# A change to a kernel

A Trainium2 kernel in Tile. Each change is traced through the code before it is run; then its result is given, and at the end why.

## The inputs

From the reference program:

~~~python
D_MODEL = 1024
BATCH = 1
SEQ = 1024
DEPTH = 1
CHUNK = 64
D_MIX = D_MODEL
LRU_WIDTH = D_MIX // 4
LRU_HEADS = 4
LRU_HEAD_DIM = LRU_WIDTH // LRU_HEADS
CONV_WIDTH = 4
LRU_C = 8.0
FOX_WIDTH = D_MIX // 2
FOX_HEAD_DIM = 64
FOX_HEADS = FOX_WIDTH // FOX_HEAD_DIM
Q_BLOCK = 128
RWKV_WIDTH = D_MIX - LRU_WIDTH - FOX_WIDTH
RWKV_HEAD_DIM = 64
RWKV_HEADS = RWKV_WIDTH // RWKV_HEAD_DIM
DECAY_RANK = 32
AAA_RANK = 32
GATE_RANK = 64
N_GROUPS = 4
EXPERTS_PER_GROUP = 4
N_EXPERTS = N_GROUPS * EXPERTS_PER_GROUP
TOP_K = 2
D_EXPERT = 256
NORM_EPS = 1e-6
GN_EPS = 64e-5
LRU_COLS = 2 * LRU_WIDTH
FOX_COLS = 3 * FOX_WIDTH + FOX_HEADS
RWKV_COLS = 3 * RWKV_WIDTH + DECAY_RANK + AAA_RANK + GATE_RANK
D_IN = LRU_COLS + FOX_COLS + RWKV_COLS
kernel_name = 'hybrid_rglru_fox_rwkv7_hiermoe'
~~~

The reference program's inputs, by name, type and shape:

~~~text
x: float32 [1, 1024, 1024]
norm1_g: float32 [1, 1024]
w_in: float32 [1, 1024, 2952]
conv_w: float32 [1, 4, 256]
conv_b: float32 [1, 256]
lru_wa: float32 [1, 4, 64, 64]
lru_ba: float32 [1, 256]
lru_wx: float32 [1, 4, 64, 64]
lru_bx: float32 [1, 256]
lru_lambda: float32 [1, 256]
lru_norm_g: float32 [1, 256]
fox_fb: float32 [1, 8]
fox_qnorm_g: float32 [1, 64]
fox_knorm_g: float32 [1, 64]
fox_norm_g: float32 [1, 512]
rwkv_mu: float32 [1, 896]
rwkv_w0: float32 [1, 256]
rwkv_w2: float32 [1, 32, 256]
rwkv_a0: float32 [1, 256]
rwkv_a2: float32 [1, 32, 256]
rwkv_g2: float32 [1, 64, 256]
rwkv_kk: float32 [1, 256]
rwkv_ka: float32 [1, 256]
rwkv_rk: float32 [1, 4, 64]
rwkv_ln_g: float32 [1, 256]
rwkv_ln_b: float32 [1, 256]
w_out: float32 [1, 1024, 1024]
norm2_g: float32 [1, 1024]
router_gw: float32 [1, 1024, 4]
router_gb: float32 [1, 4]
router_ew: float32 [1, 1024, 16]
router_eb: float32 [1, 16]
exp_w_gate: float32 [1, 16, 1024, 256]
exp_w_up: float32 [1, 16, 1024, 256]
exp_w_down: float32 [1, 16, 256, 1024]
~~~

## The kernel

This version passes the check below. Parts that the changes do not touch are left out, as marked.

~~~python
import math
from contextlib import ExitStack
import numpy as np
import concourse.bass as bass
import concourse.tile as tile
from concourse import mybir
from concourse._compat import with_exitstack
F32 = mybir.dt.float32
F16 = mybir.dt.float16
BF16 = mybir.dt.bfloat16
I32 = mybir.dt.int32
AF = mybir.ActivationFunctionType
ALU = mybir.AluOpType
AX = mybir.AxisListType
PSUM = bass.MemoryType.PSUM
DRAM = bass.MemoryType.DRAM
IOA = bass.IndirectOffsetOnAxis
P = 128
S = 1024
D = 1024
NT = S // P
NK = D // P
CH = 64
NCH = S // CH
NE = 16
CAP = 192
NG = 4
ORD = [4 * (i % NG) + i // NG for i in range(NE)]
ROWS = S + NG * CAP
EPS = 1e-6
GN_EPS = 64e-5
EXPW = math.exp(-0.5)
WS = 256.0
LS = 64.0
NQ = 7
W3 = 1.6
W2 = 1.0
FMC = (((7, 0),), ((7, 1),), ((6, 0),), ((6, 1), (0, 0)), ((5, 0),), ((5, 1), (1, 0)), ((4, 0),), ((4, 1), (2, 0)), ((3, 0),))
FMT = ((2,), (4,), (0, 5), (0, 2, 7), (1, 3, 5, 7), (0, 1, 3, 5, 6))
NPS = ()
FSM = False
WC = 0.75
WT = (31.0, 28.0)
FX = (11.0, 0.5, 1e9)
W0 = 2.0
W1 = 3.0
PSPL = True
PLO = True
HPO = 3000
NEW = 6
MTI = 2
SQV = (1, 3, 5, 7)
HFO = (0,)
MK = (4, 7)
WEX = {0: 0}
LOP = 0
NEST = 5
NES2 = 0
GOE = 4
PWX = ()
PF = 3
GB = 3
OB = 4
TSC = {0: (4, 5), 2: (6, 7), 4: (8, 9), 6: (10, 11), 8: (12, 13), 10: (14, 15)}
OHB = 1
OSC = 4.0
OLG = 2
AQ0 = (0, 1)
GOH = ()
FST = 0
LST = 2
# ... lines 72 to 74 left out
RHP = 200
RPT = ((0, 5), (5, 7), (7, 8))
LGB = 1
OFP = (4, 12, 20)
OF2 = (14, 20, 24)
OHP = 200
OHP2 = 60
PSH = 12.0 * math.log(2.0)
PV = {}
# ... lines 84 to 88 left out
NPV = _c
BR = {}
# ... lines 91 to 94 left out
NBR = _c
CF = {}
_c = 0
for _n, _w in (("id", 128), ("m0", 192), ("m1", 192), ("tri", 128), ("ones", 128), ("tin", 512),
               ("hb", 128), ("b2", 2), ("si", 64), ("tokid", 8),
               ("trash", 2 * NG), ("half", 1), ("lim", 8), ("mq", 128), ("mk", 128), ("iota", 256)):
    CF[_n] = (_c, _c + _w)
    _c += _w
NCF = _c
NC0 = CF["mq"][0]
@with_exitstack
def hybrid_layer(ctx: ExitStack, tc: tile.TileContext, d, out):
    nc = tc.nc
    V, A, G, PE = nc.vector, nc.scalar, nc.gpsimd, nc.tensor
    cnt = [0]
    def T(pool, shape, dt, tag, bufs=None):
        cnt[0] += 1
        kw = {} if bufs is None else {"bufs": bufs}
        return pool.tile(shape, dt, tag=tag, name=f"{tag}_{cnt[0]}", **kw)
    def pool(name, side=None, bufs=1, **kw):
        return tc.tile_pool(name=name, bufs=bufs, side=side, reuse_waits="tile", **kw)
    cms = {}
    def opn(name, side=None):
        cms[name] = pool(name, side)
        return cms[name].__enter__()
    def cls(*names):
        for n in names:
            cms.pop(n).__exit__(None, None, None)
    def opnp(name, side=None):
        cms[name] = tc.tile_pool(name=name, bufs=1, space=PSUM, reuse_waits="tile", side=side)
        return cms[name].__enter__()
    pc = ctx.enter_context(pool("pc"))
    py = opn("py")
    psA = opnp("psA", "right")
    psH = opnp("psH")
    pd = ctx.enter_context(tc.tile_pool(name="pd", bufs=1, space=DRAM))
    pbn = [0]
    def PB():
        return T(psA, [P, 512], F32, "pb", bufs=4)
    def PB2():
        return [PB(), PB()]
    HS = (slice(0, 512), slice(512, 1024))
    wz = T(pc, [P, 512], F16, "wz")
    G.memset(wz, 0.0)
    def warm(ps, n):
        for _ in range(n):
            PE.matmul(ps[:, 0:512], wz[:, 0:P], wz, start=True, stop=True)
# ... lines 142 to 151 left out
    def wload(src):
        st = T(pw, [P, NK, P], F32, "wst", bufs=3)
        nc.sync.dma_start(st, src)
        return st
# ... lines 156 to 167 left out
    def C(n):
        return cf[:, CF[n][0]:CF[n][1]]
    def vec(n, i=0):
        return pv[:, PV[n] + i:PV[n] + i + 1]
# ... lines 172 to 174 left out
    def B(n):
        return brow[:, BR[n][0] - 1024:BR[n][1] - 1024]
    lrf = T(px, [P, 3, 256], F32, "lrf")
    nc.sync.dma_start(lrf, d["lrw"])
    lrw = T(pc, [P, 4, 256], F16, "lrw")
    A.activation(lrw[:, 0:3], lrf, AF.Copy, scale=WS)
    V.scalar_tensor_tensor(lrw[32:64, 0:2], lrf[32:64, 0:2], WS, lrw[32:64, 0:2], op0=ALU.mult, op1=ALU.subtract)
    V.scalar_tensor_tensor(lrw[64:128, 3], lrf[64:128, 2], WS, lrw[64:128, 2], op0=ALU.mult, op1=ALU.subtract)
# ... lines 183 to 193 left out
    V.tensor_copy(idb, ident)
    smask = T(pc, [P, NCH, CH], F16, "smask")
    G.memset(smask, 1.0)
    G.memset(smask[:, :, 0:1], 0.0)
# ... lines 198 to 210 left out
    yT = [None] * NK
    def split(src, hi, lo, scale=1.0, pool=False):
        if pool:
            G.tensor_scalar(src, src, scale, None, op0=ALU.mult)
            A.copy(hi, src)
            G.tensor_tensor(lo, src, hi, op=ALU.subtract)
        else:
            A.activation(hi, src, AF.Copy, scale=scale)
            V.scalar_tensor_tensor(lo, src, scale, hi, op0=ALU.mult, op1=ALU.subtract)
    def inv_sqrt(dst, src, scale, bias, tmp):
        A.activation(tmp, src, AF.Sqrt, scale=scale, bias=bias)
        V.reciprocal(dst, tmp)
    def softplus(dst, u, n, pl, pin=False):
        au = T(pl, [P, n], F32, "sp_a")
        V.tensor_scalar(au, u, -1.0, None, op0=ALU.mult)
        V.tensor_tensor(au, au, u, op=ALU.max)
# ... lines 227 to 231 left out
        V.tensor_scalar(den, e, 2.0, None, op0=ALU.add)
        V.reciprocal(den, den)
        z = T(pl, [P, n], F32, "sp_z")
        V.tensor_tensor(z, e, den, op=ALU.mult)
        z2 = T(pl, [P, n], F32, "sp_z2")
        V.tensor_tensor(z2, z, z, op=ALU.mult)
# ... lines 238 to 242 left out
        V.tensor_tensor(acc, acc, z, op=ALU.mult)
        V.tensor_scalar(den, u, 0.0, None, op0=ALU.max)
        V.tensor_tensor(dst, den, acc, op=ALU.add)
    ss = T(px, [P, NT], F32, "ss1")
    rs = T(px, [P, NT], F32, "rs1")
    for q in range(4):
# ... lines 249 to 260 left out
        for k2 in range(4):
# ... lines 262 to 267 left out
            for j in range(2):
                k = 2 * k2 + j
                tl = slice((q % 2) * 256, (q % 2) * 256 + 256)
                A.activation(hT[q // 2][:, 0, k, tl], ps[:, j * 256:(j + 1) * 256], AF.Copy, scale=vec("g1", k))
                V.scalar_tensor_tensor(hT[q // 2][:, 1, k, tl], ps[:, j * 256:(j + 1) * 256], vec("g1", k),
                                       hT[q // 2][:, 0, k, tl], op0=ALU.mult, op1=ALU.subtract)
# ... lines 274 to 282 left out
    V.tensor_scalar(p8, spl, 8.0, None, op0=ALU.mult)
# ... lines 284 to 288 left out
        split(st, w[:, 0], w[:, 1], WS)
        ps = PB2()
        for hfs in ((0,), (1,)) if i in HFO else ((0, 1),):
            for k in range(NK):
                if k in mids:
                    yield from mids[k]()
                for wi, hi in ((0, 0), (0, 1), (1, 0)):
                    for hf in hfs:
                        PE.matmul(ps[hf], w[:, wi, k, :], hT[hf][:, hi, k, :],
                                  start=(k == 0 and wi == 0 and hi == 0), stop=(k == NK - 1 and wi == 1))
                        yield 0.213
        return ps
    def shifted(ps, i, dst):
        for hf in range(2):
            A.activation(dst[:, HS[hf]], ps[hf], AF.Copy, scale=omu[:, i:i + 1])
        for lo, hi, src in ((1, 512, ps[0][:, 0:511]), (512, 513, ps[0][:, 511:512]), (513, S, ps[1][:, 0:511])):
            V.scalar_tensor_tensor(dst[:, lo:hi], src, mu2[:, i:i + 1], dst[:, lo:hi], op0=ALU.mult, op1=ALU.add)
    pr = opn("pr", "right")
    def RA():
        return T(psR, [P, 1024], F32, "ra", bufs=1)
    def RB():
        return T(psR, [P, 512], F32, "rb", bufs=2)
    def Q(shape=None, dt=F32, bufs=NQ):
        return T(pr, shape or [P, S], dt, "q4", bufs=bufs)
    kri = T(pr, [P, NCH, 3, CH], F32, "kri")
    G.tensor_copy(kri[0:64, :, 1, :], ident[0:64, 0:64].unsqueeze(1).to_broadcast([64, NCH, CH]))
    G.tensor_copy(kri[64:128, :, 2, :], ident[64:128, 64:128].unsqueeze(1).to_broadcast([64, NCH, CH]))
    zbd = [T(pr, [P, 2, CH], F32, f"zbd{i}") for i in range(2)]
    ls = T(pr, [P, 3, S], F16, "ls")
    def mm2(ps, lhsT, rhs_t, lo, hi):
        for hf in range(2):
            PE.matmul(ps[hf] if isinstance(ps, list) else ps[:, HS[hf]], lhsT, rhs_t[lo:hi, HS[hf]], start=True, stop=True)
    def c3(ap):
        return ap.rearrange("p (c t) -> p c t", c=NCH)
    def low_rank():
        ps = yield from inproj_T(0)
        lr = Q()
        shifted(ps, 0, lr)
        A.activation(lr[0:32], lr[0:32], AF.Tanh)
        A.activation(lr[64:128], lr[64:128], AF.Sigmoid)
        for j, (a, b, c) in enumerate(((0, 32, 64), (32, 64, 64), (64, 128, 0))):
            A.activation(ls[a:b, j], lr[a:b], AF.Copy, scale=LS)
            V.scalar_tensor_tensor(ls[c:c + b - a, j], lr[a:b], LS, ls[a:b, j], op0=ALU.mult, op1=ALU.subtract)
        V.tensor_copy(ls[32:64, 0], ls[0:32, 0])
        V.tensor_copy(ls[0:32, 1], ls[32:64, 1])
    def in_k(ct, res, mids={}):
        kt_ = T(pr, [P, S], F32, "kraw")
        ps = yield from inproj_T(1 + 3 * ct, mids)
        shifted(ps, 1 + 3 * ct, kt_)
        res[ct] = [kt_, None, None]
    def in_r(ct, res, mids={}):
        rt_ = T(pr, [P, S], F32, "rraw")
        ps = yield from inproj_T(2 + 3 * ct, mids)
        shifted(ps, 2 + 3 * ct, rt_)
        res[ct][1] = rt_
    def in_v(ct, res, mids={}):
        vt_ = T(pr, [P, CH + S], F32, "vt")
        G.memset(vt_[:, 0:CH], 0.0)
        ps = yield from inproj_T(3 + 3 * ct, mids)
        shifted(ps, 3 + 3 * ct, vt_[:, CH:])
        res[ct][2] = vt_
    def rwkv(ct, res):
        cs = slice(ct * P, (ct + 1) * P)
        kt_ = res[0]
        kk = Q()
        A.activation(kk, kt_, AF.Copy, scale=vec("kk", ct))
        sq = Q()
        A.activation(sq, kk, AF.Square)
        pn = RB()
        for t in range(NT):
            PE.matmul(pn[:, 2 * t:2 * t + 2], sq[:, t * P:(t + 1) * P], C("b2"), start=True, stop=True)
        rn = T(pr, [P, 16], F32, "rn")
        A.activation(rn, pn[:, 0:16], AF.Sqrt)
        V.tensor_scalar(rn, rn, 1e-12, None, op0=ALU.max)
        V.reciprocal(rn, rn)
        rnb = sq
        A.copy(rnb.rearrange("p (a b) -> p a b", b=64), rn.unsqueeze(2).to_broadcast([P, 16, 64]))
        yield W0
        ps = RA()
        mm2(ps, lrw[0:96, 0, cs], ls[:, 0], 0, 96)
        sg = Q()
        A.activation(sg, ps, AF.Sigmoid, bias=vec("w0", ct), scale=1.0 / (LS * WS))
        cum = Q()
        V.tensor_tensor_scan(cum, smask.rearrange("p c t -> p (c t)"), sg, 0.0, op0=ALU.mult, op1=ALU.add)
        yield W2
        ps = RA()
        mm2(ps, lrw[0:96, 1, cs], ls[:, 1], 0, 96)
        at = Q()
        A.activation(at, ps, AF.Sigmoid, bias=vec("a0", ct), scale=1.0 / (LS * WS))
        gin = sg
        A.activation(gin, cum, AF.Exp, scale=-EXPW)
        gl = T(pr, [P, NCH], F32, "gl")
        G.tensor_copy(gl, c3(gin)[:, :, CH - 1])
        ginv = cum
        A.activation(ginv, cum, AF.Exp, scale=EXPW)
        yield 1.6
        ps = RA()
        for t in range(NT):
            PE.transpose(ps[:, t * P:(t + 1) * P], rnb[:, t * P:(t + 1) * P], ident)
        V.tensor_tensor(kk, kk, ps, op=ALU.mult)
        yield W3
        bk = [Q([P, 8, 2, CH]) for _ in range(2)]
        V.tensor_tensor(kri[:, :, 0, 1:], c3(kk)[:, :, 1:], c3(gin)[:, :, 0:CH - 1], op=ALU.mult)
        G.tensor_copy(kri[:, :, 0, 0:1], c3(kk)[:, :, 0:1])
        V.tensor_tensor(kk, kk, at, op=ALU.mult)
        for i in range(2):
            V.tensor_tensor(bk[i][:, :, 0, :], c3(kk)[:, 8 * i:8 * i + 8], c3(ginv)[:, 8 * i:8 * i + 8], op=ALU.mult)
        A.activation(at, at, AF.Identity, scale=vec("ka", ct), bias=oka[:, ct:ct + 1])
        V.tensor_tensor(kt_, kt_, at, op=ALU.mult)
# ... lines 398 to 401 left out
        rt_ = res[1]
        V.tensor_tensor(kri[0:64, :, 2, :], c3(rt_[0:64]), c3(gin[0:64]), op=ALU.mult)
        V.tensor_tensor(kri[64:128, :, 1, :], c3(rt_[64:128]), c3(gin[64:128]), op=ALU.mult)
        V.scalar_tensor_tensor(rt_, rt_, vec("rk", ct), kt_, op0=ALU.mult, op1=ALU.mult)
        yield 13.5
        ma = T(pr, [P, NCH, 2, 3, CH], F32, "ma")
        for c2 in range(NCH // 2):
            if c2 % 2:
                ra = RA()
                banks = [ra[:, HS[h]] for h in range(2)]
            else:
                banks = [RB(), RB()]
            for i in range(2):
                c = 2 * c2 + i
                for h in range(2):
                    PE.matmul(banks[h][:, i * 192:(i + 1) * 192], bk[c // 8][64 * h:64 * h + 64, c % 8].rearrange("p a b -> p (a b)"),
                              kri[64 * h:64 * h + 64, c].rearrange("p a b -> p (a b)"), start=True, stop=True)
            for h in range(2):
                V.tensor_tensor(ma[:, 2 * c2:2 * c2 + 2, h].rearrange("p c a b -> p c (a b)"),
                                banks[h][:, 0:384].rearrange("p (c n) -> p c n", c=2),
                                C(f"m{h}").unsqueeze(1).to_broadcast([P, 2, 192]), op=ALU.mult)
            yield 0.4
        mch = ma.rearrange("p c h s t -> p (c h) s t")
        ai = Q([P, 32, 32])
        for b in range(2):
            V.transpose(ai[32 * b:32 * b + 32], mch[32 * b:32 * b + 32, :, 0, 32 * b:32 * b + 32].rearrange("p n t -> p t n"))
        A.copy(ai[64:128], ai[0:64])
        tmp_ = Q([P, 2, 16, 32])
        tm, tp = tmp_[:, 0], tmp_[:, 1]
        G.tensor_copy(tm.rearrange("p m i -> p (m i)"), C("tin"))
        for j in range(31):
            mj = j // 2 + 1
            n = 31 - j
            V.tensor_tensor(tp[:, 0:mj, 0:n], ai[:, j + 1:32, j].unsqueeze(1).to_broadcast([P, mj, n]),
                            tm[:, 0:mj, j:j + 1].to_broadcast([P, mj, n]), op=ALU.mult)
            V.tensor_tensor(tm[:, 0:mj, j + 1:32], tm[:, 0:mj, j + 1:32], tp[:, 0:mj, 0:n], op=ALU.subtract)
        t1 = T(pd, [64, 16, 2, 32], F32, "t1", bufs=2)
        for q in range(2):
            nc.sync.dma_start(t1[:, :, q, :], tm[64 * q:64 * q + 64])
        while res[2] is None:
            yield 0.1
        vt_ = res[2]
        yield 0.3
        ps = RA()
        mm2(ps, C("hb"), rt_, 0, P)
        bv = Q()
        V.tensor_tensor(bv, vt_[:, CH:], ps, op=ALU.mult)
        uv = [Q([P, 8, 2, CH]) for _ in range(2)]
        for i in range(2):
            G.memset(uv[i][0:64], 0.0)
        for c4 in range(NCH // 4):
            ps = RB()
            for i in range(4):
                c = 4 * c4 + i
                PE.transpose(ps[:, i * P:(i + 1) * P], vt_[:, c * CH:c * CH + P], ident)
            A.copy(uv[c4 // 2][64:128, 4 * (c4 % 2):4 * (c4 % 2) + 4].rearrange("p c h v -> p (c h v)"), ps[64:128, :])
            yield 0.5
        tts = [Q([64, 16, 64]) for _ in range(2)]
        for x_ in tts:
            G.memset(x_, 0.0)
        for b in range(2):
            for i in range(2):
                nc.sync.dma_start(tts[i][32 * b:32 * b + 32, :, 32 * b:32 * b + 32],
                                  t1[32 * b + 16 * i:32 * b + 16 * i + 16].rearrange("n m q i -> (m q) n i"))
        tq_ = Q([64, 32, 32])
        t11, qt = tq_[0:32], tq_
        for i in range(2):
            V.transpose(t11[:, 16 * i:16 * i + 16], tts[i][0:32, :, 0:32])
        yield WT[ct]
        ps = RA()
        for n in range(32):
            PE.matmul(ps[32:64, n * 32:(n + 1) * 32], mch[0:32, n, 0, 32:64], t11[:, n, :], start=True, stop=True)
        A.copy(qt[32:64].rearrange("p n i -> p (n i)"), ps[32:64, :])
        yield 1.5
        ps = RA()
        for n in range(32):
            PE.matmul(ps[0:32, n * 32:(n + 1) * 32], qt[32:64, n, :], tts[n // 16][32:64, n % 16, 32:64], start=True, stop=True)
        for i in range(2):
            A.activation(tts[i][0:32, :, 32:64], ps[0:32, 512 * i:512 * i + 512].rearrange("p (n i) -> p n i", n=16), AF.Copy, scale=-1.0)
        og = Q([P, NCH, CH])
        on = uv
        for z in zbd:
            G.memset(z, 0.0)
        yps = RA()
        st = T(pr, [P, 3, NCH], F32, "gnst")
        osq = T(pr, [P, 4, CH], F32, "osq", bufs=1)
        def norm4(g):
            g4 = slice(4 * g, 4 * g + 4)
            V.tensor_reduce(st[:, 0, g4], og[:, g4], axis=AX.X, op=ALU.add)
            A.activation(st[:, 1, g4], st[:, 0, g4], AF.Copy, scale=-1.0 / CH)
            V.tensor_tensor(og[:, g4], og[:, g4], st[:, 1, g4].unsqueeze(2).to_broadcast([P, 4, CH]), op=ALU.add)
            A.activation(osq, og[:, g4], AF.Square)
            V.tensor_reduce(st[:, 0, g4], osq, axis=AX.X, op=ALU.add)
            inv_sqrt(st[:, 2, g4], st[:, 0, g4], 1.0 / CH, epsb[:, 2:3], st[:, 1, g4])
            o8 = slice(4 * (g % 2), 4 * (g % 2) + 4)
            G.memset(on[g // 2][0:64, o8, 0], 0.0)
            G.memset(on[g // 2][64:128, o8, 1], 0.0)
            for h in range(2):
                os_ = slice(64 - 64 * h, 128 - 64 * h)
                V.tensor_tensor(on[g // 2][os_, o8, h, :], og[os_, g4], st[os_, 2, g4].unsqueeze(2).to_broadcast([64, 4, CH]),
                                op=ALU.mult)
        def out4(g):
            for c in range(4 * g, 4 * g + 4):
                PE.matmul(yps[:, c * CH:(c + 1) * CH], on[c // 8][:, c % 8].rearrange("p h v -> p (h v)"), C("si"),
                          start=True, stop=True)
        yield 1.5
        for c in range(NCH):
            z0, z1 = (z.rearrange("p h v -> p (h v)") for z in (zbd[c % 2], zbd[(c + 1) % 2]))
            mc, uc = ma[:, c], uv[c // 8][:, c % 8]
            p1 = RB()
            for h in range(2):
                PE.matmul(p1[0:64, h * CH:(h + 1) * CH], mc[:, h, 0, :], uc[:, h, :], start=(h == 0), stop=False,
                          skip_group_check=True)
            if c:
                yield WC
            PE.matmul(p1[0:64, 0:P], kri[:, c, 0, :], z0, start=False, stop=True, skip_group_check=True)
            npv = T(pr, [64, P], F32, "npv", bufs=2)
            V.tensor_scalar(npv, p1[0:64, 0:P], -1.0, None, op0=ALU.mult)
            yield WC
            p2 = RB()
            for h in range(2):
                PE.matmul(p2[0:64, h * CH:(h + 1) * CH], tts[c // 8][:, 2 * (c % 8) + h, :], npv[:, h * CH:(h + 1) * CH],
                          start=True, stop=True)
            V.tensor_copy(uc[0:64].rearrange("p h v -> p (h v)"), p2[0:64, 0:P])
            p3 = RB()
            PE.matmul(p3[:, 0:P], kri[:, c, 1:3, :].rearrange("p a b -> p (a b)"), z0, start=True, stop=False,
                      skip_group_check=True)
            yield WC
            for h in range(2):
                PE.matmul(p3[:, h * CH:(h + 1) * CH], mc[:, h, 1:3, :].rearrange("p a b -> p (a b)"), uc[:, h, :],
                          start=False, stop=(h == 1), skip_group_check=True)
            V.scalar_tensor_tensor(z1, p3[:, 0:P], gl[:, c:c + 1], C("hb"), op0=ALU.mult, op1=ALU.mult)
            for h in range(2):
                os_ = slice(64 - 64 * h, 128 - 64 * h)
                A.copy(og[os_, c, :], p3[os_, h * CH:(h + 1) * CH])
            if c % 4 == 3:
                norm4(c // 4)
            if c % 4 == 2 and c > 4:
                out4(c // 4 - 1)
        gps = [RB(), RB()]
        yield 6.0
        out4(3)
        yr = Q()
        for i in range(2):
            hs_ = slice(512 * i, 512 * i + 512)
            A.activation(yr[:, hs_], yps[:, hs_], AF.Identity, scale=vec("lng", ct), bias=vec("lnb", ct))
        V.tensor_tensor(yr, yr, bv, op=ALU.add)
        y = T(py, [P, 2, S], F16, f"y{6 + ct}")
        for i in range(2):
            hs_ = slice(512 * i, 512 * i + 512)
            PE.matmul(gps[i], lrw[:, 2, cs], ls[:, 2, hs_], start=True, stop=False)
            PE.matmul(gps[i], lrw[64:128, 3, cs], ls[64:128, 2, hs_], start=False, stop=True)
            V.scalar_tensor_tensor(yr[:, hs_], gps[i], 1.0 / (LS * WS), yr[:, hs_], op0=ALU.mult, op1=ALU.mult)
        yT[6 + ct] = y
        split(yr, y[:, 0], y[:, 1])
    NL = 6
    def L():
        return T(pa4, [P, S], F32, "a4", bufs=NL)
    xcs, gis, rs_, ges, hss = {}, {}, {}, {}, {}
    def lru_x(ct):
        ps = yield from inproj_T(7 + ct)
        raw = rs_[ct] = L()
        for hf in range(2):
            A.copy(raw[:, HS[hf]], ps[hf])
        xc = xcs[ct] = L()
        A.activation(xc, raw, AF.Identity, scale=cws[:, 6 + ct:7 + ct], bias=vec("cb", ct))
        for j in range(3):
            sh = 3 - j
            V.scalar_tensor_tensor(xc[:, sh:], raw[:, 0:S - sh], cws[:, 2 * j + ct:2 * j + ct + 1], xc[:, sh:],
                                   op0=ALU.mult, op1=ALU.add)
    def gate_a(ct):
        ps = PB2()
        mm2(ps, wab[:, ct], xcs[ct], 0, P)
        for hf in range(2):
            A.activation(rs_[ct][:, HS[hf]], ps[hf], AF.Sigmoid, bias=vec("ba", ct))
        yield 1.7
    def gate_b(ct):
        ps = PB2()
        mm2(ps, wxb[:, ct], xcs[ct], 0, P)
        gi = gis[ct] = L()
        for hf in range(2):
            A.activation(gi[:, HS[hf]], ps[hf], AF.Sigmoid, bias=vec("bx", ct))
        lru_scan(ct)
        yield 1.7
    def lru_scan(ct):
        xc, r, gi = xcs[ct], rs_[ct], gis[ct]
        V.tensor_tensor(gi, gi, xc, op=ALU.mult)
        tau = xc
        A.activation(tau, r, AF.Tanh, scale=p8[:, ct:ct + 1])
        A.activation(r, r, AF.Exp, scale=m8[:, ct:ct + 1])
        a2 = L()
        A.activation(a2, r, AF.Square)
        V.scalar_tensor_tensor(tau, a2, 1.0, tau, op0=ALU.add, op1=ALU.mult)
        A.activation(tau, tau, AF.Sqrt)
        V.tensor_tensor(gi, gi, tau, op=ALU.mult)
        hss[ct] = a2
        V.tensor_tensor_scan(a2, r, gi, 0.0, op0=ALU.mult, op1=ALU.add)
    def lru_out(ct):
        ps = yield from inproj_T(9 + ct)
        r = rs_[ct]
        for hf in range(2):
            A.activation(r[:, HS[hf]], ps[hf], AF.Gelu_apprx_tanh, scale=1.0 / WS)
        V.tensor_tensor(hss[ct], hss[ct], r, op=ALU.mult)
# ... lines 605 to 607 left out
    def lru_norm():
        sqs = []
        for ct in range(2):
            sq = L()
            A.activation(sq, hss[ct], AF.Square)
            sqs.append(sq)
        G.tensor_tensor(sqs[0], sqs[0], sqs[1], op=ALU.add)
        yield 0.01
        lst["sqs"] = sqs
    def lru_norm1():
        sqs = lst["sqs"]
        pn = PB()
        for t in range(NT):
            PE.matmul(pn[:, t:t + 1], sqs[0][:, t * P:(t + 1) * P], C("ones")[:, 0:1], start=True, stop=True)
        inv_sqrt(lrs, pn[:, 0:NT], 1.0 / 256, epsb[:, 0:1], ltm)
        rb = sqs[0]
        A.copy(rb.rearrange("p (t c) -> p t c", t=NT), lrs.unsqueeze(2).to_broadcast([P, NT, P]))
        yield 2.0
    def lru_norm2():
# ... lines 627 to 633 left out
        for ct in range(2):
            y = T(py, [P, 2, S], F16, f"y{ct}")
            yT[ct] = y
            A.activation(y[:, 0], hss[ct], AF.Copy, scale=vec("lg", ct))
            V.scalar_tensor_tensor(y[:, 1], hss[ct], vec("lg", ct), y[:, 0], op0=ALU.mult, op1=ALU.subtract)
        yield 0.9
# ... lines 640 to 645 left out
    V.tensor_scalar(gqk, gqk, 0.125, None, op0=ALU.mult)
    bia = T(pc, [P, NT, 8], F32, "bia")
    def attn_proj(which, hh, mids={}):
# ... lines 649 to 652 left out
        for tq in range(4):
            ps = PB()
            for ti in range(2):
# ... lines 656 to 658 left out
                for k in range(NK):
                    for hi, wi in ((0, 0), (0, 1), (1, 0)):
                        PE.matmul(ps[:, ti * 256:(ti + 1) * 256], hT[t // 4][:, hi, k, (t % 4) * P:(t % 4) * P + P],
                                  w[:, wi, k], start=(k == 0 and hi == 0 and wi == 0), stop=(k == NK - 1 and hi == 1))
                        yield 0.107
            p3 = ps.rearrange("p (n v) -> p n v", v=64)
            ns = slice(8 * (tq % 2), 8 * (tq % 2) + 8)
            rows = slice(512 * (tq // 2), 512 * (tq // 2) + 512)
            if which == 2:
                if tq % 2 == 0:
                    v1 = T(pa4, [P, 16, 129], F16, "a4", bufs=NL)
                    G.memset(v1[:, :, 64:65], 1.0)
                A.activation(v1[:, ns, 0:64], p3, AF.Copy, scale=1.0 / WS)
                V.scalar_tensor_tensor(v1[:, ns, 65:129], p3, 1.0 / WS, v1[:, ns, 0:64], op0=ALU.mult, op1=ALU.subtract)
                if tq % 2:
                    nc.sync.dma_start(vd[rows, 4 * hh:4 * hh + 4].rearrange("(t p) h c -> p t (h c)", p=P),
# ... lines 675 to 683 left out
            inv_sqrt(qss[:, 2], qss[:, 0], 1.0 / 64, epsb[:, 1:2], qss[:, 1])
            V.tensor_tensor(s3[:, ns], p3, qss[:, 2].unsqueeze(2).to_broadcast([P, 8, 64]), op=ALU.mult)
            if which == 0:
                hi, lo = dst[:, :, 0], dst[:, :, 1]
            else:
                hi, lo = dst[:, :, 1], dst[:, :, 0]
            if tq % 2:
                if which == 1:
                    G.tensor_tensor(s3, s3, gqk.unsqueeze(1).to_broadcast([P, 16, 64]), op=ALU.mult)
                A.copy(hi, s3)
                (G if PLO else V).tensor_tensor(lo, s3, hi, op=ALU.subtract)
                dd_ = qd if which == 0 else kd
# ... lines 696 to 698 left out
    def forget1():
# ... lines 700 to 711 left out
        pf3 = pf_[:, 0:128].rearrange("p (t s h) -> p t s h", s=2, h=8)
        A.copy(u3, pf3[:, :, 1])
        V.tensor_tensor(u3, u3, pf3[:, :, 0], op=ALU.add)
        V.scalar_tensor_tensor(u3, u3, -1.0 / WS, B("fb").unsqueeze(1).to_broadcast([P, NT, 8]), op0=ALU.mult, op1=ALU.subtract)
# ... lines 716 to 721 left out
        ps = PB()
# ... lines 723 to 730 left out
        V.tensor_scalar(bia, ncq, PSH, None, op0=ALU.add)
# ... lines 732 to 736 left out
    def forget3():
        cst = fst["cst"]
        pst = PB().bitcast(F16)[:, 0:S]
        for t in range(NT):
            PE.transpose(pst[0:16, t * P:(t + 1) * P], cst[:, t].rearrange("p h r -> p (h r)"), id16)
        crow = T(pa4, [16, S], F16, "crow")
        V.tensor_copy(crow, pst[0:16, :])
        nc.sync.dma_start(crd, crow)
        yield 0.5
    ins, nxt = {}, {}
    wo = [None] * 4
    def wload_o(i):
        w = wo[i] = T(pw, [P, 2, 2, D], F16, "w16", bufs=2)
        for j in range(2):
            st = T(pw, [P, D], F32, "wst", bufs=3)
            nc.sync.dma_start(st, d["wo"][i][:, j])
            split(st, w[:, 0, j], w[:, 1, j], WS)
    mxs = {}
    def fload0():
        qk = fst["qk"] = T(pa4, [P, 2, S], F16, "a4", bufs=NL)
        mxs[0] = T(pa4, [P, 2, NT], F32, "mx0")
        nc.sync.dma_start(qk[:, 0], qd[:, 0, :], transpose=True)
        nc.sync.dma_start(qk[:, 1], kd.rearrange("s h c -> s (h c)")[:, 64:192], transpose=True)
        nc.sync.dma_start(qk[64:68, 0], d["qr"][0])
        nc.sync.dma_start(qk[64:66, 1], crd[0:2, :])
        nc.sync.dma_start(qk[66:68, 1], d["qr"][1, 2:4])
        yield 0.01
    def fmax0(*cs):
        q0, k0 = fst["qk"][:, 0], fst["qk"][:, 1]
        ps, o = PB(), 0
        for qt, i in cs:
            s0, s1 = 512 * i, min((qt + 1) * P, 512 * i + 512)
            n = s1 - s0
            dg = s1 == (qt + 1) * P
            PE.matmul(ps[:, o:o + n], q0[0:68, qt * P:(qt + 1) * P], k0[0:68, s0:s1], start=True, stop=not dg)
            if dg:
                PE.matmul(ps[:, o + n - P:o + n], idb, mqb, start=False, stop=True)
            V.tensor_reduce(mxs[0][:, i, qt:qt + 1], ps[:, o:o + n], axis=AX.X, op=ALU.max)
            o += n
        yield 0.213 * o / 512
    def wo_first():
        wload_o(0)
        yield 0.01
# ... lines 780 to 805 left out
    with tc.manual_schedule(engines={mybir.EngineType.PE}):
        dn = dense()
        def dfill(t):
            while t > 0:
                c = next(dn, None)
                if c is None:
                    return
                t -= c
        for ct in range(2):
# ... lines 815 to 818 left out
            while True:
# ... lines 820 to 823 left out
                dfill(w)
    cls("psR", "pr")
    pf = opn("pf", "right")
    psF = opnp("psF")
    def FB(tag, dt=F32, bufs=1):
        t = T(psF if tag in ("s", "ob") else psM, [P, 512], F32, tag, bufs=bufs)
        return t if dt == F32 else t.bitcast(dt)
    KPL = (0, 2, 4, 6, 8, 10)
    KHV = (3, 7)
    KHP = ()
    MAXO = (0, 1, 2, 3, 4, 5, 6, 7)
    MXO, SHA, SHB, PRI = -2, 7, 9, 2
    LAG, FST = 3, 1
    FIL = (2, 2, 2, 2, 2, 2, 2, 2, 2, 2, 2, 2)
    NSB, NM, NO, NOP = 2, 2, 2, 2
    ops_, obs, pvs = {}, {}, {}
    def vload(i, j):
        nc.sync.dma_start(vst[i][j].rearrange("p t h c -> p t (h c)"),
                            vd[512 * i:512 * i + 512, 4 * j:4 * j + 4].rearrange("(t p) h c -> p t (h c)", p=P))
    def fox_pre(h, first=False):
        q3, k1, k2, ql, kh = (T(pf, [P, S], F16, n, bufs=b) for n, b in (("q3", 3), ("k1", 3), ("k2", 2), ("ql", 2), ("kh", 3)))
        sm = nc.scalar if first and FSM else nc.sync
# ... lines 846 to 857 left out
        if h:
            mxs[h] = T(pf, [P, 2, NT], F32, "mx", bufs=2)
    def fox_max(h, qt, tag="m", nb=NM):
        q3, k1 = ops_[h][0:2]
        n = (qt + 1) * P
        for i, s0 in enumerate(range(0, n, 512)):
            s1 = min(n, s0 + 512)
            sp = FB(tag, bufs=nb)[:, 0:s1 - s0]
            PE.matmul(sp, q3[0:68, qt * P:(qt + 1) * P], k1[0:68, s0:s1], start=True, stop=(s1 < n))
            if s1 == n:
                PE.matmul(sp[:, s1 - s0 - P:s1 - s0], idb, mqb, start=False, stop=True)
            V.tensor_reduce(mxs[h][:, i, qt:qt + 1], sp, axis=AX.X, op=ALU.max)
    def fox_shift(h, tag="m", nb=NM):
        mx = mxs[h][:, 0]
        V.tensor_tensor(mx[:, 4:8], mx[:, 4:8], mxs[h][:, 1, 4:8], op=ALU.max)
        mst = T(pf, [P, NT, 4], F16, "mst", bufs=2)
        G.memset(mst[:, :, 0:2], 64.0)
        V.tensor_scalar(mst[:, :, 2], mx, -1.0 / 64, None, op0=ALU.mult)
        V.scalar_tensor_tensor(mst[:, :, 3], mx, -1.0 / 64, mst[:, :, 2], op0=ALU.mult, op1=ALU.subtract)
        yield
        ps = FB(tag, F16, bufs=nb)
        for t in range(NT):
            PE.transpose(ps[64:68, t * P:(t + 1) * P], mst[:, t], id16)
        A.copy(ops_[h][0][64:68, :], ps[64:68, :])
    SEGS = [(0, kt) for kt in range(4)] + [(1, kt) for kt in range(NT)]
    def fox_av(h, seg):
        i, kt = SEGS[seg]
        q3, _, k2, ql, kh = ops_[h]
# ... lines 886 to 889 left out
        sp = FB("s", bufs=NSB)[:, 0:n]
        PE.matmul(sp, kh[:, n0:n0 + P], ql[:, s0:s1], start=True, stop=False)
        PE.matmul(sp, k2[0:68, n0:n0 + P], q3[0:68, s0:s1], start=False, stop=not dg)
        if dg:
            PE.matmul(sp[:, 0:P], idb, mkb, start=False, stop=True)
        pfx = T(pf, [P, 512], F32, "pfx", bufs=5)[:, 0:n]
        A.activation(pfx, sp, AF.Exp, bias=bia[:, kt, h:h + 1])
# ... lines 897 to 905 left out
        (G if seg in KPL else V).tensor_tensor(ptl, pfx, pth, op=ALU.subtract)
    def fox_pv(h, seg):
# ... lines 908 to 914 left out
        ob = obs[h, i]
        for qt in range(s0 // P, s1 // P):
            j = qt % 4
            qs = slice(qt * P - s0, (qt + 1) * P - s0)
            PE.matmul(ob[:, j * 65:j * 65 + 65], pth[:, qs], vv, start=(kt == 0 and j == 0), stop=False,
                      skip_group_check=True)
            PE.matmul(ob[:, j * 65:j * 65 + 64], pth[:, qs], vw, start=False, stop=False, skip_group_check=True)
            PE.matmul(ob[:, j * 65:j * 65 + 65], ptl[:, qs], vv, start=False, stop=(kt == qt and j == 3),
                      skip_group_check=True)
        if kt == 4 * i + 3:
# ... lines 925 to 966 left out
        for _ in fox_shift(0, "s", NSB):
# ... lines 968 to 976 left out
    def rnorm(tq, h):
        if h < 7:
            return
        ts = slice(4 * tq, 4 * tq + 4)
        V.tensor_reduce(orr[:, 0, ts], oss[:, ts], axis=AX.X, op=ALU.add)
        inv_sqrt(orr[:, 2, ts], orr[:, 0, ts], 1.0 / 512, epsb[:, 0:1], orr[:, 1, ts])
        V.tensor_scalar(orr[:, 2, ts], orr[:, 2, ts], 1.0 / (WS * OSC), None, op0=ALU.mult)
    def otrans(c, tq):
        ps = FB("op", bufs=NOP)
        for ti in range(4):
            PE.transpose(ps[:, ti * P:(ti + 1) * P], oal[tq][:, ti, c * P:(c + 1) * P], ident)
        qs = slice(tq * 512, (tq + 1) * 512)
        A.activation(yT[2 + c][:, 0, qs], ps, AF.Copy, scale=fg4[:, c:c + 1])
        V.scalar_tensor_tensor(yT[2 + c][:, 1, qs], ps, fg4[:, c:c + 1], yT[2 + c][:, 0, qs], op0=ALU.mult, op1=ALU.subtract)
    TRS = {}
# ... lines 992 to 999 left out
        def at(u, f):
            sched.setdefault(max(u, 0), []).append(f)
# ... lines 1002 to 1028 left out
        for _ in fill:
# ... lines 1030 to 1035 left out
    def PO(tag, dt=F32, bufs=2):
        t = T(psO, [P, 512], F32, tag, bufs=bufs)
        return t if dt == F32 else t.bitcast(dt)
# ... lines 1039 to 1045 left out
    G.memset(wsb, WS)
    def wexp(e, pool_=False):
        r = wx.setdefault(e, [])
        for i in range(len(r), 3):
# ... lines 1050 to 1086 left out
    def R(*shape):
        cnt[0] += 1
        return pt.tile([P] + list(shape), F32, tag=f"r{cnt[0]}", name=f"r{cnt[0]}")
# ... lines 1090 to 1103 left out
    HF = [slice(0, 512), slice(512, 1024)]
# ... lines 1105 to 1109 left out
        ps = T(psA, [P, 1024], F32, "pa", bufs=2)
# ... lines 1111 to 1129 left out
        def squares():
            sq = T(pw, [P, D], F32, "wst", bufs=3) if t == NT - 1 else tf
            for hf in range(2):
                A.activation(sq[:, HF[hf]], x1[:, HF[hf]], AF.Square, accum_out=s2[:, hf, t:t + 1])
                if hf == 0:
                    V.tensor_scalar(s2[:, 2, t:t + 1], s2[:, 0, t:t + 1], 1.0 / D, EPS, op0=ALU.mult, op1=ALU.add)
            inv_sqrt(s2[:, 3, t:t + 1], s2[:, 1, t:t + 1], 1.0 / D, s2[:, 2, t:t + 1], s2[:, 0, t:t + 1])
# ... lines 1137 to 1176 left out
        ps = PO("lg", bufs=LGB)
# ... lines 1178 to 1186 left out
    def onehot(e, oh, tiles):
        for t in tiles:
            (G if e in GOH else V).tensor_scalar(oh[:, t], iota16, posm[:, ORD[e], t:t + 1], None, op0=ALU.is_equal)
    def te(ap, t0, t1):
        return ap[:, :, t0:t1].rearrange("p e t -> p t e")
    def select(t0, t1):
        n = t1 - t0
        L = lg[:, t0:t1].rearrange("p t (q e) -> p (t q) e", e=4)
# ... lines 1195 to 1210 left out
    def prefix(ps, t, own=True):
        for x in range(t):
            PE.matmul(ps[:, t * NE:(t + 1) * NE], one16, M16[:, :, x], start=(x == 0), stop=False)
        if own:
            PE.matmul(ps[:, t * NE:(t + 1) * NE], tri16, M16[:, :, t], start=(t == 0), stop=True)
    def K(*shape):
        cnt[0] += 1
        return T(pk, [P] + list(shape), F32, f"k{cnt[0]}")
    mx = K(NT, 5)
    ex = K(NT, 20)
    def shifted_logits(t0, t1):
        L = lg[:, t0:t1].rearrange("p t (q e) -> p (t q) e", e=4)
        m = mx[:, t0:t1].rearrange("p t q -> p (t q)")
        V.tensor_reduce(m, L, axis=AX.X, op=ALU.max)
        V.tensor_tensor(ex[:, t0:t1].rearrange("p t (q e) -> p (t q) e", e=4), L,
                        m.unsqueeze(2).to_broadcast([P, 5 * (t1 - t0), 4]), op=ALU.subtract)
    def weights():
        W = K(NT, NE)
        V.tensor_tensor(W, ex[:, :, 4:20], M16.rearrange("p e t -> p t e"), op=ALU.mult)
        sm = K(NT)
        V.tensor_reduce(sm, W, axis=AX.X, op=ALU.add)
# ... lines 1232 to 1235 left out
        V.tensor_tensor(W, W, sm.unsqueeze(2).to_broadcast([P, NT, NE]), op=ALU.mult)
        i1, i2, i3 = (info[:, :, :, c].rearrange("p e t -> p t e") for c in (2, 3, 4))
        V.tensor_copy(i1, W)
        V.tensor_tensor(W, W, i1, op=ALU.subtract)
        V.tensor_copy(i2, W)
        V.tensor_tensor(i3, W, i2, op=ALU.subtract)
    def table_mm(e, j, oh, ps, c0=0, c1=5):
        for b in range(2):
            for t in range(NT):
                PE.matmul(ps[:, (2 * j + b) * 5 + c0:(2 * j + b) * 5 + c1], oh[:, t, b * P:(b + 1) * P],
                          info[:, ORD[e], t, c0:c1], start=(t == 0), stop=(t == NT - 1))
# ... lines 1247 to 1267 left out
    def table_w(ps, n):
        tb = ps[:, 0:10 * n].rearrange("p (n c) -> p n c", c=5)
        ww = T(pk, [P, 8], F32, "ww", bufs=7)
        w_ = ww[:, 0:2 * n]
        V.tensor_reduce(w_, tb[:, :, 2:5], axis=AX.X, op=ALU.add)
        V.tensor_scalar(w_, w_, 1.0 / (4096.0 * WS), None, op0=ALU.mult)
        return ww
# ... lines 1275 to 1314 left out
    V.tensor_reduce(nr, rds, axis=AX.X, op=ALU.add)
# ... lines 1316 to 1319 left out
    def PM(tag, n=512, dt=F32, bufs=1):
        t = T(psM, [P, n], F32, tag, bufs=bufs)
        return t if dt == F32 else t.bitcast(dt)
# ... lines 1323 to 1327 left out
    def gather(e, j, tab):
        gi = tab[1]
        g1 = T(pm, [P, 2 * D], F16, "g1", bufs=GB)
        G.indirect_dma_start(g1, None, td, IOA(ap=gi[:, 2 * j:2 * j + 1], axis=0), bounds_check=S - 1)
        if e >= 2 and e % 2:
            return g1, None
        g2 = T(pm, [P, 2 * D], F16, "g2", bufs=2)
        if e < 2:
            G.indirect_dma_start(g2[0:64], None, td, IOA(ap=gi[0:64, 2 * j + 1:2 * j + 2], axis=0), bounds_check=S - 1)
        else:
            G.indirect_dma_start(g2, None, td, IOA(ap=gi[:, 4:5], axis=0), bounds_check=S - 1)
        return g1, g2
    def evac(dst, src, act):
        if act:
            A.copy(dst, src)
        else:
            V.tensor_copy(dst, src)
    def transp(tgp, x, g1, g2, aq=(0,)):
        def turned(ps, c, g, i, k, n=P):
            PE.transpose(ps[:, c:c + n], g[0:n, i * D + k * P:i * D + (k + 1) * P], id16[0:n, 0:n])
# ... lines 1348 to 1358 left out
        for g in (g1, g2):
            if g is None:
                continue
            for i in range(2):
# ... lines 1363 to 1370 left out
                yield
    def gate_up(w, tg, fill, last=False):
        pg = [PM("pg", bufs=2), PM("pg", bufs=2)]
        sg = T(pm3, [P, 2 * CAP], F32, "sg", bufs=2)
        hd = T(pm3, [P, 2, 2, CAP], F16, "hd", bufs=2)
        hdf = hd.rearrange("p s f c -> p s (f c)")
        def hidden(c):
            A.activation(sg[:, c], pg[0][:, c], AF.Silu, scale=1.0 / WS)
            V.scalar_tensor_tensor(sg[:, c], pg[1][:, c], 1.0 / WS, sg[:, c], op0=ALU.mult, op1=ALU.mult)
            A.copy(hdf[:, 0, c], sg[:, c])
            V.tensor_tensor(hdf[:, 1, c], sg[:, c], hdf[:, 0, c], op=ALU.subtract)
# ... lines 1382 to 1396 left out
    def scattered(e, dma):
        mine = dma.ins
        for x, others in puts.items():
            for o in others:
                if x == e or x % NG != e % NG:
                    tc.declare_no_dep(mine, o, reason="rows of another expert group, or of other slots")
        for o in puts[e - NG] if e >= NG else [b.ins for b in base]:
            tc.add_manual_dep(mine, o.name, mybir.DependencyInfo(mybir.DependencyClass.Sync, mybir.DependencyReason.DATA),
                              reason="rows that may be the same")
        puts.setdefault(e, []).append(mine)
    def looped(dma):
        for x in range(NE - NG, NE):
            for o in puts[x]:
                tc.add_manual_dep(dma.ins, o.name, mybir.DependencyInfo(mybir.DependencyClass.Sync, mybir.DependencyReason.DATA),
                                  reason="rows that may be the same")
    def down(w, hd, j, tab, e, last=False, rel=True):
        ww, gi, si = tab
        wd = w[2].rearrange("p s (f c) -> p s f c", f=2)
        pa_ = PM("pa", 1024)
        pb_ = PM("pb")
        def product(a):
            for f in range(2):
                for hi, wi in ((0, 0), (0, 1), (1, 0)):
                    st, sp = (f == 0 and hi == 0 and wi == 0), (f == 1 and hi == 1)
                    for hf in range(2):
                        cs = slice(hf * 512, (hf + 1) * 512)
                        if a:
                            PE.matmul(pa_[:, cs], hd[:, hi, f, 0:P], wd[:, wi, f, cs], start=st, stop=sp)
                        else:
                            PE.matmul(pb_[64 * hf:64 * hf + 64, :], hd[:, hi, f, P:CAP], wd[:, wi, f, cs],
                                      start=st, stop=sp)
# ... lines 1428 to 1448 left out
    TABS = ((4, 2), (6, 2), (8, 2), (10, 2), (12, 2), (14, 2))
# ... lines 1450 to 1454 left out
            def oh_(x):
                if x < NE and x not in ohs:
                    ohs[x] = T(pm3, [P, NT, 256], F16, "oh", bufs=OB)
                    onehot(x, ohs[x], range(NT))
            def tm_(x):
                if x >= NE:
                    return
                e0, j, n = grp[x]
                if j == 0:
                    pss[e0] = PM("tb")
                table_mm(x, j, ohs[x], pss[e0])
                if j == n - 1:
                    tb = (table_w(pss[e0], n), *table_idx(pss[e0], n, e0 % NG))
                    for i in range(n):
                        tabs[e0 + i] = (i, tb)
            def gath(e):
                if e < NE:
                    gs[e] = gather(e, *tabs[e])
            def newtg():
                return T(pm, [P, 2, 2, NK, CAP], F16, "tg", bufs=2)
# ... lines 1475 to 1509 left out
            def later(e, rest):
                if TSC.get(e - 1, ()):
                    for _ in range(LST):
                        next(rest, None)
                        yield
                for x in TSC.get(e - 1, ()):
                    tm_(x)
                gath(e + 3)
                yield from rest
# ... lines 1519 to 1560 left out
    def put(n, a):
        c[:, CF[n][0]:CF[n][1]] = a
# ... lines 1563 to 1566 left out
    one = np.ones((P, CH), np.float32)
# ... lines 1568 to 1587 left out
def _pack(inp):
# ... lines 1589 to 1598 left out
    def kp(m):
        return m.reshape(NK, P, -1).transpose(1, 0, 2)
# ... lines 1601 to 1610 left out
    def put(n, v):
        v = v.reshape(-1, P).T
        pv[:, PV[n]:PV[n] + v.shape[1]] = v
# ... lines 1614 to 1624 left out
    for j, (k, n) in enumerate((("rwkv_w2", 3), ("rwkv_a2", 3), ("rwkv_g2", 2))):
        lrw[0:n * a[k][0].shape[0], j] = np.tile(a[k][0], (n, 1))
    o["lrw"] = lrw
    def bd(m):
        r = np.zeros((P, 2, P), np.float32)
        for h in range(4):
            q = 64 * (h % 2)
            r[q:q + 64, h // 2, q:q + 64] = m[h]
        return r
# ... lines 1634 to 1642 left out
_OUT = ((ROWS, D), "float32")
def kernel(**inputs):
# ... lines 1645 to 1648 left out
    for name, a in _pack(inputs).items():
        arrays[f"in_{name}_dram"] = a
        d[name] = nc.dram_tensor(f"in_{name}_dram", a.shape, mybir.dt.from_np(a.dtype), kind="ExternalInput").ap()
    out = nc.dram_tensor("out_0_dram", _OUT[0], mybir.dt.from_np(np.dtype(_OUT[1])), kind="ExternalOutput").ap()
# ... lines 1653 to 1657 left out
~~~

## The check

Each version is built for the chip and then run in the instruction-level simulator with its race detector on. The run must end, and the outputs must be finite and agree with the reference within bounds. A version can fail by a data race, a semaphore race, a deadlock, NaN or inf, wrong values, a read of memory that it has not written, or a refusal by the build. The simulator fills memory that was never written with NaN and refuses most reads of bytes that still belong to an earlier tile. Tile gives a tile its slot at its first write; tiles of one tag take their slots in the order in which the code first writes them, while other ready work may be reordered; a deadlock over slots is found when the kernel is built.

## Change 1, to the kernel above

~~~diff
--- before.py
+++ after.py
@@ -313,7 +313,7 @@
     kri = T(pr, [P, NCH, 3, CH], F32, "kri")
     G.tensor_copy(kri[0:64, :, 1, :], ident[0:64, 0:64].unsqueeze(1).to_broadcast([64, NCH, CH]))
     G.tensor_copy(kri[64:128, :, 2, :], ident[64:128, 64:128].unsqueeze(1).to_broadcast([64, NCH, CH]))
-    zbd = [T(pr, [P, 2, CH], F32, f"zbd{i}") for i in range(2)]
+    zbd = [T(pr, [P, CH], F32, f"zbd{i}") for i in range(2)]
     ls = T(pr, [P, 3, S], F16, "ls")
     def mm2(ps, lhsT, rhs_t, lo, hi):
         for hf in range(2):
@@ -447,8 +447,6 @@
         bv = Q()
         V.tensor_tensor(bv, vt_[:, CH:], ps, op=ALU.mult)
         uv = [Q([P, 8, 2, CH]) for _ in range(2)]
-        for i in range(2):
-            G.memset(uv[i][0:64], 0.0)
         for c4 in range(NCH // 4):
             ps = RB()
             for i in range(4):
@@ -456,17 +454,19 @@
                 PE.transpose(ps[:, i * P:(i + 1) * P], vt_[:, c * CH:c * CH + P], ident)
             A.copy(uv[c4 // 2][64:128, 4 * (c4 % 2):4 * (c4 % 2) + 4].rearrange("p c h v -> p (c h v)"), ps[64:128, :])
             yield 0.5
-        tts = [Q([64, 16, 64]) for _ in range(2)]
-        for x_ in tts:
-            G.memset(x_, 0.0)
+        tdg = Q([64, 32, 32])
         for b in range(2):
-            for i in range(2):
-                nc.sync.dma_start(tts[i][32 * b:32 * b + 32, :, 32 * b:32 * b + 32],
-                                  t1[32 * b + 16 * i:32 * b + 16 * i + 16].rearrange("n m q i -> (m q) n i"))
+            nc.sync.dma_start(tdg[32 * b:32 * b + 32], t1[32 * b:32 * b + 32].rearrange("n m q i -> (m q) n i"))
+        ttp = Q([P, NCH, CH])
+        G.memset(ttp, 0.0)
+        for h in range(2):
+            for b in range(2):
+                nc.sync.dma_start(ttp[64 * h + 32 * b:64 * h + 32 * b + 32, :, 32 * b:32 * b + 32],
+                                  t1[32 * b:32 * b + 32].rearrange("(c h) m q i -> h (m q) c i", h=2)[h])
         tq_ = Q([64, 32, 32])
         t11, qt = tq_[0:32], tq_
         for i in range(2):
-            V.transpose(t11[:, 16 * i:16 * i + 16], tts[i][0:32, :, 0:32])
+            V.transpose(t11[:, 16 * i:16 * i + 16], tdg[0:32, 16 * i:16 * i + 16])
         yield WT[ct]
         ps = RA()
         for n in range(32):
@@ -475,9 +475,10 @@
         yield 1.5
         ps = RA()
         for n in range(32):
-            PE.matmul(ps[0:32, n * 32:(n + 1) * 32], qt[32:64, n, :], tts[n // 16][32:64, n % 16, 32:64], start=True, stop=True)
-        for i in range(2):
-            A.activation(tts[i][0:32, :, 32:64], ps[0:32, 512 * i:512 * i + 512].rearrange("p (n i) -> p n i", n=16), AF.Copy, scale=-1.0)
+            PE.matmul(ps[0:32, n * 32:(n + 1) * 32], qt[32:64, n, :], tdg[32:64, n, :], start=True, stop=True)
+        for h in range(2):
+            A.activation(ttp[64 * h:64 * h + 32, :, 32:64], ps[0:32].rearrange("p (c h i) -> p h c i", h=2, i=32)[:, h], AF.Copy,
+                         scale=-1.0)
         og = Q([P, NCH, CH])
         on = uv
         for z in zbd:
@@ -506,34 +507,39 @@
                           start=True, stop=True)
         yield 1.5
         for c in range(NCH):
-            z0, z1 = (z.rearrange("p h v -> p (h v)") for z in (zbd[c % 2], zbd[(c + 1) % 2]))
+            z0, z1 = zbd[c % 2], zbd[(c + 1) % 2]
             mc, uc = ma[:, c], uv[c // 8][:, c % 8]
+            hd = (slice(0, 64), slice(64, 128))
             p1 = RB()
             for h in range(2):
-                PE.matmul(p1[0:64, h * CH:(h + 1) * CH], mc[:, h, 0, :], uc[:, h, :], start=(h == 0), stop=False,
+                PE.matmul(p1[hd[h], 0:CH], mc[64:128, h, 0, :], uc[64:128, h, :], start=True, stop=False,
                           skip_group_check=True)
             if c:
                 yield WC
-            PE.matmul(p1[0:64, 0:P], kri[:, c, 0, :], z0, start=False, stop=True, skip_group_check=True)
-            npv = T(pr, [64, P], F32, "npv", bufs=2)
-            V.tensor_scalar(npv, p1[0:64, 0:P], -1.0, None, op0=ALU.mult)
+            for h in range(2):
+                PE.matmul(p1[hd[h], 0:CH], kri[hd[h], c, 0, :], z0[hd[h]], start=False, stop=True, skip_group_check=True)
+            npv = T(pr, [P, CH], F32, "npv", bufs=2)
+            V.tensor_scalar(npv, p1[:, 0:CH], -1.0, None, op0=ALU.mult)
+            zg = T(pr, [P, CH], F32, "zg", bufs=2)
+            A.activation(zg, z0, AF.Copy, scale=gl[:, c:c + 1])
             yield WC
             p2 = RB()
             for h in range(2):
-                PE.matmul(p2[0:64, h * CH:(h + 1) * CH], tts[c // 8][:, 2 * (c % 8) + h, :], npv[:, h * CH:(h + 1) * CH],
-                          start=True, stop=True)
-            V.tensor_copy(uc[0:64].rearrange("p h v -> p (h v)"), p2[0:64, 0:P])
+                PE.matmul(p2[hd[h], 0:CH], ttp[hd[h], c, :], npv[hd[h]], start=True, stop=True)
+            V.tensor_copy(uc[0:64, 0, :], p2[0:64, 0:CH])
+            A.copy(uc[0:64, 1, :], p2[64:128, 0:CH])
             p3 = RB()
-            PE.matmul(p3[:, 0:P], kri[:, c, 1:3, :].rearrange("p a b -> p (a b)"), z0, start=True, stop=False,
-                      skip_group_check=True)
+            for h in range(2):
+                PE.matmul(p3[hd[1 - h], CH:P], kri[hd[h], c, 2 - h, :], z0[hd[h]], start=True, stop=False,
+                          skip_group_check=True)
             yield WC
             for h in range(2):
-                PE.matmul(p3[:, h * CH:(h + 1) * CH], mc[:, h, 1:3, :].rearrange("p a b -> p (a b)"), uc[:, h, :],
-                          start=False, stop=(h == 1), skip_group_check=True)
-            V.scalar_tensor_tensor(z1, p3[:, 0:P], gl[:, c:c + 1], C("hb"), op0=ALU.mult, op1=ALU.mult)
+                PE.matmul(p3[hd[h], 0:CH], mc[:, h, 1 + h, :], uc[:, h, :], start=False, stop=True, skip_group_check=True)
             for h in range(2):
-                os_ = slice(64 - 64 * h, 128 - 64 * h)
-                A.copy(og[os_, c, :], p3[os_, h * CH:(h + 1) * CH])
+                PE.matmul(p3[hd[1 - h], CH:P], mc[:, h, 2 - h, :], uc[:, h, :], start=False, stop=True,
+                          skip_group_check=True)
+            V.scalar_tensor_tensor(z1, p3[:, 0:CH], gl[:, c:c + 1], zg, op0=ALU.mult, op1=ALU.add)
+            A.copy(og[:, c, :], p3[:, CH:P])
             if c % 4 == 3:
                 norm4(c // 4)
             if c % 4 == 2 and c > 4:
~~~

### Trace

1. The diff, hunk by hunk.
- Hunk 1: `zbd` goes from [128, 2, 64] to [128, 64] F32.
- Hunk 2: the memset of `uv[i][0:64]` is removed.
- Hunk 3: the two `tts` tiles become `tdg` [64, 32, 32] and `ttp` [128, 16, 64], tag "q4", filled by 2 and 4 DMAs from `t1`. `V.transpose` reads `tdg`.
- Hunk 4: the second 32-matmul loop reads `tdg[32:64]`. ScalarE writes `ttp[64h:64h+32, :, 32:64]` from `ps[0:32]`.
- Hunk 5: the chunk loop puts head h on partitions `hd[h]`. `p1`, `p2`, `p3` (tag "rb", one bank each) get matmuls with 64-partition operands. `npv` becomes [128, 64], `zg` is new, and `z1` and `og` are formed differently.

2. Slots and space. `tdg` is 32·32·4 = 4096 bytes per partition and `ttp` 16·64·4 = 4096, the "q4" size. Two tiles replace two. Can the live set exceed `NQ = 7`? At most it is `bv`, `uv[0]`, `uv[1]`, `tdg`, `ttp`, `tq_`, `og`, which is 7. `tdg` and `tq_` are last read in the second 32-matmul loop, which does not depend on `og` or `yr`, so `yr` finds a slot. In `pr`, `zbd` saves 512 bytes, `npv` saves 512, `zg` adds 512. Space shrinks.

3. The removed memset. Who writes `uv[..][0:64]` before a read? `p1` now reads only `uc[64:128, h, :]`, written by the `A.copy` after the transposes. The `p3` matmuls read `uc[:, h, :]` after `V.tensor_copy(uc[0:64, 0, :], ...)` and `A.copy(uc[0:64, 1, :], ...)`. `out4` reads `on`, whose four quarters `norm4` writes with two memsets and two multiplies. The waits that went with the memset were slot waits, and they move to the new first write, the `A.copy` at c4 = 0 and c4 = 2. Old rows 0:64 of `uc` were zero during `p1`, so dropping those rows of `mc` leaves the product unchanged.

4. Indices of `tdg` and `ttp`. The old code read `tts[c // 8][:, 2 * (c % 8) + h]`, so chain n = 2c + h: c = 0 gives 0 and 1, c = 9 gives 18 and 19, c = 15 gives 30 and 31. The split `"(c h) m q i -> h (m q) c i"` gives the same n, and so does `"p (c h i) -> p h c i"` over 1024 columns. The DMA destinations start at partitions 0, 32, 64, 96 with columns 0:32, 32:64, 0:32, 32:64. The activations fill partitions 0:32 and 64:96 at columns 32:64. `G.memset(ttp, 0.0)` covers the remaining blocks. Both DMA sides take partitions from dim 0 and end in contiguous runs of 32. All of `tdg` is written by b = 0, 1.

5. Values of the state update. `kri[0:64]` holds the identity in slot 1 and r in slot 2; `kri[64:128]` holds r in slot 1 and the identity in slot 2. `2 - h` picks r for both heads, and `1 + h` picks the state slot of `mc`. The old update was gl·(z0 + mcᵀu) under the mask `hb`. The new one is `p3[:, 0:CH]`·gl + `zg` with `zg` = gl·z0, the same sum. Head h's output lands on `hd[1 - h]`, equal to the old `os_`, so `og[:, c, :]` keeps its layout. `zbd` is zeroed by `G.memset(z, 0.0)` before c = 0.

6. Written-bits of `p3`. Does `p3[hd[h], 0:CH]` with `start=False` add onto stale data? The Trainium skill, "PSUM — Partial Sum Buffer", states that a first matmul clears the bits of the whole bank on the quadrants it writes. h = 0 writes partitions 64:128 with `start=True`, h = 1 writes 0:64, so all four quadrants are cleared and only columns 64:128 are set again. Columns 0:64 are then overwritten, and columns 64:128 accumulate. In `p1` each half has its own start on its own quadrants. The sums are right if the writes land in order.

7. Row tiles in `p1`. The Trainium skill, "TensorE: Matmul & The Clock Gate", states that the row of the tile position is the start partition of the operands and the column is the output's start partition, and that matmuls in distinct row groups run concurrently. At c = 0 the four matmuls are:
- M0: `mc[64:128, 0, 0, :]`, row 64, writes `p1[0:64, 0:64]`.
- M1: `mc[64:128, 1, 0, :]`, row 64, writes `p1[64:128, 0:64]`.
- M2: `kri[0:64, 0, 0, :]`, row 0, writes `p1[0:64, 0:64]`.
- M3: `kri[64:128, 0, 0, :]`, row 64, writes `p1[64:128, 0:64]`.

M0 and M2 are both 64×64 tiles, from different row tiles, on the same bank, quadrants 0 and 1, the same 64 columns. Does a wait lie between them? `if c: yield WC` is skipped at c = 0, so they are two instructions apart under `tc.manual_schedule`. M2's inputs are `kri` and `z0`. At c = 0 these come from early VectorE and GpSimd writes. At c = 1, 8 or 15, `z0` comes from the `scalar_tensor_tensor` of chunk c−1, which depends on that chunk's `p3` and not on M0. Tile gives these two TensorE instructions queue order only, which does not suffice across row tiles of one tile size in one bank quadrant. The Trainium skill, "PSUM — Partial Sum Buffer", states that software must synchronise different row tiles on one bank, and that such writes to one bank × quadrant raise a collision at four or more columns. Here there are 64. The unchanged `ma` loop keeps this rule with `banks[h]`, one bank per row tile. In `p1` nothing orders M0 against M2: a PSUM bank conflict, present at ct = 0, c = 0 on every schedule. `dense`, which supplies the filler at c ≥ 1, is left out, and the finding does not rest on it.

8. `p2` and `p3`. In `p2`, row 0 writes partitions 0:64 and row 64 writes 64:128 back to back. The first two `p3` matmuls cross over, row 0 to 64:128 and row 64 to 0:64. These pairs share a bank but not a quadrant, so they conflict under the whole-bank wording and not under the measured one. They come after `p1` anyway.

9. Other new operands. In every new matmul both operands start on the same partition, 0 or 64, and outputs start at 0 or 64. `V.tensor_copy` and `A.copy` both read the `p2` bank, as the `z1` update and the `og` copy do for `p3`; Tile serialises same-bank pairs of two engines within a tile. The `z1` update has one PSUM input, with `zg` and `gl` starting at partition 0. `zg` reads `z0` after its writer, and `bufs=2` with one write and one read per chunk cannot lock. The ScalarE copies that shift partitions use quadrant starts, 0 to 64 and 64 to 0.

10. Weighing. Slots, coverage, indices and values close in steps 2 to 6, and step 9 finds no operand for the build to refuse. The certain fault is step 7, with the pairs of step 8 possible and later. The forecast is that the kernel builds and the race detector reports the conflict between row tiles 64 and 0 on `p1[0:64, 0:CH]` in the first chunk.

Verdict before the run: it fails with a data race (chance of passing: 14 in 100).

### Result

The version failed with a data race.

~~~text
PsumBankConflict: PSUM bank conflict (core 0): PE WRITE(rb_191_1253) and the earlier PE WRITE(rb_191_1253) both use PSUM bank 1, partitions 0-31, and nothing orders them: the earlier instruction is PE instruction #987 and engine PE is only synchronized with PE instructions through #922. PSUM collision: two Tensor Engine matmuls from different row tiles (stationary operands at SBUF partitions 64 and 0, tiling mode 64x64) write the same PSUM bank quadrant (partitions 0-63 and 0-63) without ordering. The PE array runs different row tiles of one tiling mode concurrently; on trn2 this is NRT error 1004 (PSUM_COLLISION) at 4 or more fp32 columns per matmul and silently wrong sums at 1-2 columns.
Prior Instruction I-1254 :  PE Matmult out=[dt.float32@rb_191_1253_set:[[512, 64], [1, 64]]] in=[dt.float32@q4_150_918_set+65536:[[1024, 64], [1, 64]], dt.float32@ma_132_763_set+393216:[[6144, 64], [1, 64]]] start_tensor_calc=True stop_tensor_calc=False tile_size=(64, 64) tile_position=(64, 0) 
Current Instruction I-1256 :  PE Matmult out=[dt.float32@rb_191_1253_set:[[512, 64], [1, 64]]] in=[dt.float32@zbd0_86_415_set:[[64, 64], [1, 64]], dt.float32@kri_85_412_set:[[3072, 64], [1, 64]]] start_tensor_calc=False stop_tensor_calc=True tile_size=(64, 64) tile_position=(0, 0) 
~~~

## Trying a fix

Step 7 found this fault. Prior `I-1254` is its M0, row 64, reading `ma_132`; current `I-1256` is M2, row 0, reading `kri_85`. Both are 64x64 tiles writing `rb_191_1253`, partitions 0-63 of bank 1. A repair must give each product its own bank.

~~~diff
--- before.py
+++ after.py
@@ -513,12 +513,14 @@
             p1 = RB()
             for h in range(2):
-                PE.matmul(p1[hd[h], 0:CH], mc[64:128, h, 0, :], uc[64:128, h, :], start=True, stop=False,
+                PE.matmul(p1[hd[h], 0:CH], mc[64:128, h, 0, :], uc[64:128, h, :], start=True, stop=True,
                           skip_group_check=True)
+            npv = T(pr, [P, CH], F32, "npv", bufs=2)
+            V.tensor_scalar(npv, p1[:, 0:CH], -1.0, None, op0=ALU.mult)
+            pz = RB()
             if c:
                 yield WC
             for h in range(2):
-                PE.matmul(p1[hd[h], 0:CH], kri[hd[h], c, 0, :], z0[hd[h]], start=False, stop=True, skip_group_check=True)
-            npv = T(pr, [P, CH], F32, "npv", bufs=2)
-            V.tensor_scalar(npv, p1[:, 0:CH], -1.0, None, op0=ALU.mult)
+                PE.matmul(pz[hd[h], 0:CH], kri[hd[h], c, 0, :], z0[hd[h]], start=True, stop=True, skip_group_check=True)
+            V.tensor_tensor(npv, npv, pz[:, 0:CH], op=ALU.subtract)
             zg = T(pr, [P, CH], F32, "zg", bufs=2)
             A.activation(zg, z0, AF.Copy, scale=gl[:, c:c + 1])
~~~

`p1` now sees only row tile 64, and `pz` gets rows 0 and 64 on separate quadrants; VectorE forms the same negative sum with one PSUM input per instruction. Four "rb" tiles per chunk alternate over two slots, each read before its successor needs it. The remaining risk is `p3`, where 64-row and 128-row matmuls share quadrants; the unchanged `gps` pair mixes row sizes likewise and passed. `p2` crosses no quadrant. Chance of passing: 82 in 100.

The patched version passed the check.

The run confirms that a bank per product cures the conflict; the patched version was not run on a chip. "A repair must give each product its own bank" is too strong: one row tile for both products, or a wait between them, would also do. The patch gives up the accumulation in `p1` for one more "rb" tile and one more VectorE instruction per chunk, and keeps the change otherwise.

## Why change 1 failed

The message gives the deciding rule: different row tiles of one tiling mode must not write one bank quadrant unordered. The Trainium skill, "PSUM — Partial Sum Buffer", reports the error for this as measured, so a run on a chip would be expected to raise it (not run). In the original kernel the `p1` matmuls took 128-partition operands from partition 0, a single row tile.

The trace in hindsight. Step 7 decided it.

Step 9 is false in "both operands start on the same partition, 0 or 64": the changed matmul on `qt[32:64, n, :]` and `tdg[32:64, n, :]` starts at partition 32. This did not affect the outcome.

What step 8 describes, row tiles sharing a bank in different quadrants, remains in the patched version in `p2` and `p3`; it is also in `pz`, from the two `kri` matmuls, which shared `p1` in the same way in the failing version and which step 8 did not list. The checker accepts it; on a chip it is not run. The patched version still leaves the memset out and keeps the indices and the state update of steps 3 to 6, and its pass bears those steps out in the simulator. Step 7 named the left-out `dense` without resting on it.

To carry over. When a change narrows full-height matmul operands to per-head 64-partition slices, list each matmul's operand start partition and output partitions per PSUM tile. Two matmuls of one tile size from different start partitions must not write the same bank quadrant with only queue order between them.
